# A change to a kernel

A Trainium2 kernel in Tile. Each change is traced through the code before it is run; then its result is given, and at the end why.

## The inputs

From the reference program:

~~~python
D_MODEL = 1024
BATCH = 1
SEQ = 256
DEPTH = 2
N_MIXERS = 2
N_A_LAYERS = (DEPTH + 1) // 2
N_B_LAYERS = DEPTH // 2
EPS = 1e-6
D_FF = ((8 * D_MODEL // 3 + 127) // 128) * 128
A_DK = 128
A_DV = 128
A_HEADS = D_MODEL // A_DK
A_CONV = 4
A_CHUNK = 64
B_HD = 64
B_HEADS = D_MODEL // B_HD
B_KV_HEADS = 4
B_WINDOW = 128
B_BLOCK = 128
DEPTH_2 = 1
HEAD_DIM = 64
ATTN_Q_HEADS = D_MODEL // (2 * HEAD_DIM)
ATTN_KV_HEADS = ATTN_Q_HEADS // 4
ATTN_GROUP = ATTN_Q_HEADS // ATTN_KV_HEADS
ATTN_WIDTH = ATTN_Q_HEADS * HEAD_DIM
KV_WIDTH = ATTN_KV_HEADS * HEAD_DIM
WINDOW = 128
BLOCK = 128
ROPE_THETA = 500000.0
ROT_DIM = HEAD_DIM // 4
RWKV_HEADS = D_MODEL // (2 * HEAD_DIM)
RWKV_WIDTH = RWKV_HEADS * HEAD_DIM
DECAY_RANK = 64
ICLR_RANK = 64
GATE_RANK = 128
N_BRANCH = 2
D_FF_2 = 4 * D_MODEL
PLE_DIM = 256
NORM_EPS = 1e-6
GN_EPS = 64e-5
O_Q = 0
O_K = O_Q + ATTN_WIDTH
O_V = O_K + KV_WIDTH
O_RWKV = O_V + KV_WIDTH
O_GATE = O_RWKV + RWKV_COLS
_drawn_inputs = setup_inputs
def setup_inputs(seed=0):
    out = dict(first_inputs(seed))
    for name, value in second_inputs(seed + 1).items():
        if name != "x":
            out[name + "_2"] = value
    return out
def setup_inputs(seed=0):
    import zlib
    import numpy as np
    out = dict(_drawn_inputs(seed))
    spreads = {}
    factors = {'ffn1_norm': 3.741,
     'ffn2_norm': 4.946,
     'a_out_norm': 4.998,
     'b_sinks': 8.577,
     'q_norm_2': 8.0,
     'k_norm_2': 8.0,
     'sink_2': 8.0,
     'w2_2': 4.435,
     'k_k_2': 4.038,
     'k_a_2': 3.266,
     'lnx_w_2': 3.857,
     'lnx_b_2': 8.0,
     'norm_ple_2': 26.328,
     'b_b_in': 6.519,
     'b_b_out': 6.877}
    for name, (base, spread) in spreads.items():
        noise = np.random.default_rng([zlib.crc32(name.encode()), seed]).standard_normal(out[name].shape)
        drawn = base * np.exp(spread * noise) if base else spread * noise
        out[name] = __import__('jax').numpy.asarray(drawn.astype(out[name].dtype))
    for name, factor in factors.items():
        out[name] = (out[name] * factor).astype(out[name].dtype)
    return out
~~~

## The kernel

This version passes the check below. Parts that the changes do not touch are left out, as marked.

~~~python
from contextlib import ExitStack
from itertools import chain as chained
import numpy as np
import concourse.bass as bass
import concourse.tile as tile
from concourse import mybir
F32 = mybir.dt.float32
F32R = mybir.dt.float32r
AF = mybir.ActivationFunctionType
ALU = mybir.AluOpType
PSUM = bass.MemoryType.PSUM
P = 128
D = 1024
KT = D // P
NFF = 22
EPS = 1e-6
NEG = -1e30
VEC_COLS = {}
def _vec_layout():
    at = 0
    for name, n in (
        ("ffn1_0", 8), ("ffn1_1", 8), ("mix_0", 8), ("mix_1", 8), ("ffn2_0", 8), ("ffn2_1", 8),
        ("norm_mix", 8), ("norm_ffn", 8), ("norm_ple", 8), ("conv", 96), ("b_qk", 10),
        ("mu", 14), ("a0", 8), ("k_k", 4), ("k_a", 4), ("r_k", 8), ("final", 8),
        ("lnx_w", 4), ("lnx_b", 4), ("out_norm", 1),
    ):
        VEC_COLS[name] = (at, n)
        at += n
    return at
VEC_N = _vec_layout()
ROW_COLS = {}
def _row_layout():
    at = 0
    for name, n in (
        ("final", 1024), ("b_out", 1024), ("b_v", 256), ("dt", 8), ("A_log", 8),
        ("sinks_b", 16), ("sink_2", 8), ("w0", 1024),
        ("qk_norm", 128),
    ):
        ROW_COLS[name] = (at, n)
        at += n
    return at
ROW_N = _row_layout()
def _consts():
# ... lines 44 to 62 left out
    for d in range(2):
        m = np.zeros((P, 2, P), np.float32)
        for step in range(2):
# ... lines 66 to 70 left out
            m[:, step] = np.where(direct[None, :], at[:, None] <= at[None, :], at[:, None] < at[None, :])
        rw.append((f"m{d}", m.reshape(P, 2 * P)))
    groups["scan"] = rw
    half = 8
# ... lines 75 to 81 left out
        at = 0
# ... lines 83 to 87 left out
CONSTS, CONST_COLS = _consts()
def program(tc, a, out, stages=None):
    with ExitStack() as ctx:
        _program(ctx, tc, a, out, stages)
def _program(ctx, tc, a, out, stages):
    nc = tc.nc
    def on(name):
        return stages is None or name in stages
    cpool = ctx.enter_context(tc.tile_pool(name="const", bufs=1))
    wpool = ctx.enter_context(tc.tile_pool(name="weights", bufs=1))
    hpool = ctx.enter_context(tc.tile_pool(name="acts", bufs=1))
    psA = ctx.enter_context(tc.tile_pool(name="psA", bufs=4, space=PSUM))
    psB = ctx.enter_context(tc.tile_pool(name="psB", bufs=4, space=PSUM))
    def bank(pool=None):
        pool = pool or psB
        return pool.tile([P, 512], F32, tag="A" if pool is psA else "B", name="bank")
    x = [[cpool.tile([P, 512], F32, tag=f"x{h}{n}", name=f"x{h}{n}") for n in range(2)] for h in range(2)]
# ... lines 105 to 107 left out
    cst = {}
    def consts(pool, group):
        v = a["c_" + group]
        cst[group] = pool.tile(list(v.shape), F32, tag="c_" + group, name="c_" + group)
        nc.sync.dma_start(cst[group], v)
    consts(cpool, "base")
    vec = cpool.tile([P, VEC_N], F32, tag="vec", name="vec")
    nc.sync.dma_start(vec, a["vec"])
    def C(name):
        g, o, n = CONST_COLS[name]
        return cst[g][:, o:o + n]
    def V(name):
        o, n = VEC_COLS[name]
        return vec[:, o:o + n]
    def load_row(pool, name, tag=None):
        o, n = ROW_COLS[name]
        t = pool.tile([P, n], F32, tag=tag or "row_" + name, name="row_" + name)
        nc.sync.dma_start(t, a["rows"][0, o:o + n].partition_broadcast(P))
        return t
    ident, ones = C("ident"), C("ones")
    mhalf = cpool.tile([P, 16], F32, tag="mhalf", name="mhalf")
    nc.vector.memset(mhalf, -0.5)
    def weights(ap, pool=None, pieces=1):
        n = ap.shape[-1]
        raw = wpool.tile([P, n], F32, tag="raw", bufs=3, name="raw")
        nc.sync.dma_start(raw, ap)
        hi, lo = ((pool or wpool).tile([P, n], F32R, tag=t, bufs=5, name=t) for t in ("wh", "wl"))
        for i in range(pieces):
            c = slice(i * n // pieces, (i + 1) * n // pieces)
            nc.scalar.copy(hi[:, c], raw[:, c])
            nc.vector.tensor_tensor(lo[:, c], raw[:, c], hi.bitcast(F32)[:, c], ALU.subtract)
        return hi, lo
    def mm3(o, l, r, start, stop, **kw):
        nc.tensor.matmul(o, l[0], r[0], start=start, stop=False, **kw)
        nc.tensor.matmul(o, l[0], r[1], start=False, stop=False, **kw)
        nc.tensor.matmul(o, l[1], r[0], start=False, stop=stop, **kw)
    def mm(o, lhsT, rhs, start=True, stop=True, **kw):
        nc.tensor.matmul(o, lhsT, rhs, start=start, stop=stop, **kw)
    def rsqrt(o, in_, n):
        nc.gpsimd.tensor_tensor(o, in_, mhalf[:, :n], ALU.pow)
    def rsqrt_dve(o, in_, n):
        y, h, q = (hpool.tile([P, n], F32, tag=f"rsq{j}", bufs=2, name="rsq") for j in range(3))
        I32 = mybir.dt.int32
        nc.vector.tensor_scalar(y.bitcast(I32), in_.bitcast(I32), -0.5, 1597463007.0, ALU.mult, ALU.add)
        nc.vector.tensor_scalar(h, in_, -0.5, None, ALU.mult)
        for j in range(3):
            nc.vector.tensor_tensor(q, y, y, ALU.mult)
            nc.vector.tensor_tensor(q, q, h, ALU.mult)
            nc.vector.scalar_tensor_tensor(o if j == 2 else y, q, 1.5, y, ALU.add, ALU.mult)
    def split_act(src, n, tag="aT", bufs=3, scale=None, pool=None):
        hi, lo = ((pool or hpool).tile([P, n], F32R, tag=tag + t, bufs=bufs, name=tag) for t in "hl")
        if scale is None:
            nc.scalar.copy(hi, src)
            nc.vector.tensor_tensor(lo, src, hi.bitcast(F32), ALU.subtract)
        else:
            nc.scalar.activation(hi, src, AF.Copy, scale=scale)
            nc.vector.scalar_tensor_tensor(lo, src, scale, hi.bitcast(F32), ALU.mult, ALU.subtract)
        return hi, lo
    class norm_T:
        def __init__(self, wn):
            self.wn, self.t = wn, []
            self._half()
            close()
        def __len__(self):
            return KT
        def __getitem__(self, k):
            if k >= 3 and len(self.t) < KT:
                self._half()
            return self.t[k]
        def _half(self):
            for _ in range(KT // 4):
                ps, k0 = bank(), len(self.t)
                for q in range(2):
                    n, c = divmod(k0 + q, 4)
                    for h in range(2):
                        nc.tensor.transpose(ps[:, q * 256 + h * P:q * 256 + (h + 1) * P], x[h][n][:, c * P:(c + 1) * P], ident)
                for q in range(2):
                    hi = hpool.tile([P, 256], F32R, tag="hTh", bufs=8, name="hTh")
                    lo = hpool.tile([P, 256], F32R, tag="hTl", bufs=8, name="hTl")
                    src, w = ps[:, q * 256:(q + 1) * 256], self.wn[:, k0 + q:k0 + q + 1]
                    nc.scalar.activation(hi, src, AF.Copy, scale=w)
                    nc.vector.scalar_tensor_tensor(lo, src, w, hi.bitcast(F32), ALU.mult, ALU.subtract)
                    self.t.append((hi, lo))
    def norm_stats():
        st = hpool.tile([P, 8], F32, tag="nstat", bufs=2, name="nstat")
        for n in range(2):
            for h in range(2):
                junk = hpool.tile([P, 512], F32, tag="junk", bufs=1, name="junk")
                nc.scalar.activation(junk, x[h][n], AF.Square, accum_out=st[:, n * 2 + h:n * 2 + h + 1])
        nc.vector.tensor_tensor(st[:, 4:6], st[:, 0:2], st[:, 2:4], ALU.add)
        nc.vector.tensor_scalar(st[:, 4:6], st[:, 4:6], 1.0 / D, EPS, ALU.mult, ALU.add)
        rstd = hpool.tile([P, 2], F32, tag="rstd", bufs=2, name="rstd")
        rsqrt(rstd, st[:, 4:6], 2)
        return rstd
    def across(rstd):
        ps = bank()
        for h in range(2):
            dg = hpool.tile([P, P], F32, tag="dg", bufs=2, name="dg")
            nc.vector.tensor_scalar(dg, ident, rstd[:, h:h + 1], None, ALU.mult)
            mm(ps[:, h * P:(h + 1) * P], ones, dg)
        rb = hpool.tile([P, 256], F32, tag="rb", bufs=1, name="rb")
        nc.scalar.copy(rb, ps[:, :256])
        return rb
    def token_steps(hT, blocks, n, accs):
        per = 1024 // n
        for i, ap in enumerate(blocks):
            w = weights(ap)
            for q in range(per):
                k = per * i + q
                for h in range(2):
                    mm3(accs[h][:, :n], [t[:, h * P:(h + 1) * P] for t in hT[k]],
                        [t[:, q * n:(q + 1) * n] for t in w], k == 0, k == len(hT) - 1)
                    yield 3 * n / 2400, 0
    def token_major(hT, blocks, n, pool=None):
        accs = [bank(pool or psA) for _ in range(2)]
        for _ in token_steps(hT, blocks, n, accs):
            pass
        return accs
    def channel_steps(hT, ap, ps):
        w = weights(ap)
        for k in range(KT):
            mm3(ps, [t[:, k * P:(k + 1) * P] for t in w], hT[k], k == 0, k == KT - 1)
            yield 0.32, 0
    def channel_major(hT, ap, pool=None):
        ps = bank(pool)[:, :256]
        for _ in channel_steps(hT, ap, ps):
            pass
        return ps
    def weave(chains, fill=(), share=0.0, ahead=200, slack=1.0):
        fill = iter(fill)
        now, owed, left = 0.0, 0.0, [[0.0, i, c] for i, c in enumerate(chains)]
        while left:
            e = min(left, key=lambda e: e[:2])
# ... lines 241 to 258 left out
    class Residual:
        def __init__(self, total, scale=None, hold=3):
            self.acc = None
            self.total, self.scale, self.hold = total, scale, hold
            self.i, self.held = 0, []
        def _mms(self, i, aT, w, n):
            for h in range(2):
                mm3(self.acc[h][n], [t[:, h * P:(h + 1) * P] for t in aT],
                    [t[:, n * 512:(n + 1) * 512] for t in w], i == 0, i == self.total - 1)
        def add(self, aT, w):
            i = self.i
            self.i += 1
            if self.acc is None:
                self.acc = [[bank(psA) for _ in range(2)] for _ in range(2)]
            if i < self.total - self.hold:
                for n in range(2):
                    self._mms(i, aT, w, n)
                return
            self.held.append((i, aT, w))
            if self.i == self.total:
                self._half(0)
                opened.append(self)
        def _half(self, n):
            for e in self.held:
                self._mms(*e, n)
            for h in range(2):
                if self.scale is None:
                    nc.vector.tensor_tensor(x[h][n], self.acc[h][n], x[h][n], ALU.add)
                else:
                    sc = self.scale if isinstance(self.scale, float) else self.scale[:, h:h + 1]
                    nc.vector.scalar_tensor_tensor(x[h][n], self.acc[h][n], sc, x[h][n], ALU.mult, ALU.add)
    opened = []
    def close():
        while opened:
            opened.pop()._half(1)
    def ffn(w, wn, own, hold=4, at=2):
        hT = norm_T(wn)
        rb = None
        half = hpool.tile([P, 2], F32, tag="half", bufs=2, name="half")
        res = Residual(NFF, half, hold)
        pend = None
        for j in range(NFF):
            g, u, d = (weights(w[j, :, i * 1024:(i + 1) * 1024], own if i == 2 and j >= at else None, 2) for i in range(3))
            ps = bank()
            for k in range(KT):
                for i, t in enumerate((g, u)):
                    mm3(ps[:, i * 256:(i + 1) * 256], [z[:, k * P:(k + 1) * P] for z in t], hT[k],
                        k == 0 and i == 0, k == KT - 1, skip_group_check=True)
            if rb is None:
                rstd = norm_stats()
                nc.vector.tensor_scalar(half, rstd, 0.5, None, ALU.mult)
                rb = across(rstd)
            gs = hpool.tile([P, 256], F32, tag="gs", bufs=2, name="gs")
            nc.vector.tensor_tensor(gs, ps[:, 0:256], rb, ALU.mult)
            nc.scalar.activation(gs, gs, AF.Silu)
            av = hpool.tile([P, 256], F32, tag="av", bufs=2, name="av")
            nc.vector.tensor_tensor(av, ps[:, 256:512], gs, ALU.mult)
            if pend:
                res.add(*pend)
            pend = (split_act(av, 256, bufs=hold + 1, pool=own), d)
        res.add(*pend)
    q32 = [slice(32 * r, 32 * r + 32) for r in range(4)]
    def inverse_scratch(tl, nu):
        un = tl([nu, 136], "iun")
        nc.vector.tensor_copy(un, C("unit").unsqueeze(1).to_broadcast([P, nu, 136]))
        return un
    def tri_inverse(tl, Lc, off, nu, sign, unit, X, ydst=None):
        W = nu * 32
        uv = lambda y: y.rearrange("p (u s) -> p u s", u=nu)
        uf = lambda y: y.rearrange("p u s -> p (u s)")
        halves = lambda y: y.rearrange("p u (a s) -> p u a s", a=2)
        grid = lambda m: C(m).unsqueeze(1).unsqueeze(3).to_broadcast([P, nu, 2, 16])
        op = ALU.subtract if sign > 0 else ALU.add
        Lm, Ld = tl([nu, 32], "iLm"), tl([nu, 16], "iLd")
        nc.vector.tensor_tensor(halves(Lm), halves(Lc), grid("nhalf" if sign > 0 else "half"), ALU.mult)
        nc.vector.tensor_tensor(Ld, Lm[:, :, 0:16], Lm[:, :, 16:32], ALU.add)
        Yc = tl([nu, 16], "iYc")
        for k in range(16):
            o = k * (k + 1) // 2
            if k:
                row = tl([nu, 16], "irow", 3)[:, :, 0:k]
                nc.vector.stream_shuffle(row, Ld[:, :, 0:k], [i // 16 * 16 + k for i in range(32)])
                nc.vector.tensor_tensor(unit[:, :, o:o + k], row, Yc[:, :, 0:k], ALU.mult)
            nc.vector.tensor_reduce(Yc[:, :, k], unit[:, :, o:o + k + 1], mybir.AxisListType.X, ALU.add)
        Y, Xt = tl([nu, 32], "iY"), tl([nu, 32], "iX")
        nc.vector.tensor_tensor(halves(Y), Yc.unsqueeze(2).to_broadcast([P, nu, 2, 16]), grid("half"), ALU.mult)
        nc.vector.transpose(uf(Xt), uf(Y))
        yield 0, 14.0
        ps = bank()
        for u in range(nu):
            for r in q32:
                mm(ps[r, u * 32:u * 32 + 32], Lc[r, u], Y[r, u])
        T = tl([nu, 32], "iT")
        nc.vector.tensor_tensor(T, uv(ps[:, :W]), C("lev4").unsqueeze(1).to_broadcast([P, nu, 32]), ALU.mult)
        yield 0.15 * nu, 1.6
        ps = bank()
# ... lines 355 to 364 left out
        T = tl([nu, 32], "iT")
        ps = bank()
# ... lines 367 to 369 left out
        for l in low:
            nc.scalar.copy(T[l], uv(ps[l, :W]))
        for i, r in enumerate(q32):
            c = slice(i % 2 * 32, i % 2 * 32 + 32)
            nc.scalar.copy(X[r, :, c], Xt[r])
            if ydst:
                nc.scalar.copy(ydst(r)[:, :, c], Y[r])
        yield 0.08 * nu, 1.6
        ps = bank()
# ... lines 379 to 388 left out
    def deltanet():
        H, HG, HEAD_LAG = 8, 4, 9.5
        GATES_AT = (8,)
        SC = P ** -0.5
        hT = norm_T(V("mix_0"))
        with tc.tile_pool(name="delta", bufs=1) as dp:
            def tl(shape, tag, bufs=1, dt=F32):
                return dp.tile([P] + list(shape), dt, tag=tag, bufs=bufs, name=tag)
            def col(tag):
                return tl([2, H], "c_" + tag)
            def flat(t):
                return t.rearrange("p c h -> p (c h)")
# ... lines 401 to 403 left out
            dt, alog = (load_row(dp, n) for n in ("dt", "A_log"))
            wba = tl([KT * 16], "wba")
            nc.sync.dma_start(wba, a["a_w_ba"])
            consts(dp, "inv")
            wbah, wbal = tl([KT * 16], "wbah", dt=F32R), tl([KT * 16], "wbal", dt=F32R)
            nc.scalar.copy(wbah, wba)
            nc.vector.tensor_tensor(wbal, wba, wbah.bitcast(F32), ALU.subtract)
            beta, e, g, z, G, eG, kd, rq = (col(n) for n in ("beta", "e", "g", "z", "G", "eG", "kd", "rq"))
            tiles = [[tl([8, P], n, 2) for n in ("GA", "GL")] for gr in range(2)]
            rb = rstd = None
            decayed = []
            def setup():
                nonlocal rb, rstd
                pb = bank()
                for k in range(KT):
                    mm3(pb[:16, :256], [t[:, k * 16:(k + 1) * 16] for t in (wbah, wbal)], hT[k], k == 0, k == KT - 1)
                rstd = norm_stats()
                yield 2.6, 0
                if rb is None:
                    rb = across(rstd)
                baT = dp.tile([16, 256], F32, tag="baT", name="baT")
                nc.scalar.copy(baT, pb[:16, :256])
                yield 0.2, 0.8
                ps = bank()
                for c in range(2):
                    nc.tensor.transpose(ps[:, c * 16:(c + 1) * 16], baT[:, c * P:(c + 1) * P], ident[:16, :16])
                ba = tl([2, 16], "ba")
                for c in range(2):
# ... lines 432 to 449 left out
                yield 0.1, 3.0
                for gr, (GA, GL) in enumerate(tiles):
                    for c in range(2):
                        gt = tl([HG, P], ("S1", "qs")[c])
# ... lines 454 to 463 left out
                        yield 0.85, 2.0
                    decayed.append(gr)
            conv = V("conv").rearrange("p (t j) -> p t j", j=4)
            unit = inverse_scratch(tl, 8)
# ... lines 468 to 471 left out
            def project(h, i, dst):
                ps = bank(psA)[:, :256]
                nonlocal rb
                yield from channel_steps(hT, a["a_w_qkv"][h, i], ps)
                if rb is None:
                    rb = across(rstd)
                xp = tl([260], "xp", 2)
                nc.vector.memset(xp[:, 0:3], 0.0)
                nc.vector.tensor_tensor(xp[:, 3:259], ps, rb, ALU.mult)
                acc = tl([256], "cacc", 2)
                cw = conv[:, i * 8 + h]
# ... lines 483 to 488 left out
            groups = []
            for gr, (GA, GL) in enumerate(tiles):
                s = Group()
                groups.append(s)
                s.gr, s.A, s.L, s.K, s.Q, s.done = gr, GA, GL, [], [], [0, 0, 0]
                s.R = tl([8, P], "R", 2)
                s.kdt = tl([HG, P], "kdt", 2)
                s.b2e = tl([2, HG], "b2e", 2)
                s.rb = tl([2, HG], "rb", 2)
            def stream():
                late, t = [], 0.0
                def run(gen):
                    nonlocal t
                    for r in gen:
                        t += r[0]
                        yield r
                        while late and late[0][0] <= t and len(decayed) > late[0][2].gr:
                            f = late.pop(0)
                            f[1](*f[2:])
                            yield 0.8, 0
                todo = [(gr, i, hh) for gr, i in ((0, 1), (1, 1), (0, 2), (0, 0), (1, 2), (1, 0)) for hh in range(HG)]
                for n, (gr, i, hh) in enumerate(todo):
                    if n in GATES_AT:
                        yield from run(gates(GATES_AT.index(n)))
                    s, h = groups[gr], HG * gr + hh
                    dst = tl([2, P], "qkv"[i], (5, 8, 3)[i])
                    yield from run(project(h, i, dst))
                    late.append((t + HEAD_LAG, (queries, keys, values)[i], s, hh, h, dst))
                for n in range(2):
                    if zs[n] is None:
                        yield from run(gates(n))
                yield from outputs(0)
            def norms(y, pt, at):
                sq = tl([2, P], "sq", 2)
                nc.scalar.activation(sq, y, AF.Square)
                for c in range(2):
                    mm(pt[:, at + c:at + c + 1], sq[:, c], ones[:, 0:1])
                r = tl([2], "rn", 3)
                nc.vector.tensor_scalar(r, pt[:, at:at + 2], EPS, None, ALU.add)
                rsqrt(r, r, 2)
                return r
            def keys(s, hh, h, K):
                s.K.append(K)
                pt = bank()
                for c in range(2):
                    mm(pt[:, c * P:(c + 1) * P], K[:, c], K[:, c])
                nc.tensor.transpose(pt[:, 256:384], K[:, 0], ident)
                rk = norms(K, pt, 384)
                nc.vector.tensor_tensor(s.rb[:, :, hh], rk, beta[:, :, h], ALU.mult)
                b2 = tl([2], "b2", 2)
                nc.vector.tensor_tensor(b2, s.rb[:, :, hh], rk, ALU.mult)
                for c in range(2):
                    nc.vector.scalar_tensor_tensor(s.L[:, HG * c + hh], pt[:, c * P:(c + 1) * P], b2[:, c:c + 1],
# ... lines 542 to 545 left out
            def values(s, hh, h, vT):
                pt = bank()
                for c in range(2):
                    nc.tensor.transpose(pt[:, c * P:(c + 1) * P], vT[:, c], ident)
                for c in range(2):
                    nc.scalar.activation(s.R[:, HG * c + hh], pt[:, c * P:(c + 1) * P], AF.Copy, scale=s.rb[:, c, hh:hh + 1])
                s.done[2] += 1
            def queries(s, hh, h, Q):
                s.Q.append(Q)
                pt = bank()
                for c in range(2):
                    mm(pt[:, c * P:(c + 1) * P], s.K[hh][:, c], Q[:, c])
                r = norms(Q, pt, 256)
                nc.vector.tensor_scalar(rq[:, :, h], r, SC, None, ALU.mult)
                hv = s.A.rearrange("p (c e) s -> p c e s", c=2)[:, :, hh]
                nc.vector.tensor_tensor(hv, v3(pt[:, :256]), hv, ALU.mult)
                s.done[0] += 1
            def until(s, i):
                while s.done[i] < HG:
                    yield 0, 0.5
            def scales(s, c):
                ssq, m4 = tl([HG], "ssq", 2), tl([HG], "m4", 2)
                for h in range(HG):
                    junk = tl([P], "junk2")
                    nc.scalar.activation(junk, s.O[:, HG * c + h], AF.Square, accum_out=ssq[:, h:h + 1])
                rqp = rq[:, c, HG * s.gr:HG * s.gr + HG]
                nc.vector.tensor_tensor(m4, rqp, rqp, ALU.mult)
                nc.vector.tensor_tensor(m4, m4, ssq, ALU.mult)
                nc.vector.tensor_scalar(m4, m4, 1.0 / P, EPS, ALU.mult, ALU.add)
                rsqrt(m4, m4, HG)
                nc.vector.tensor_tensor(s.cs4[:, c], m4, rqp, ALU.mult)
            def chain(s):
# ... lines 578 to 580 left out
                for r in q32:
                    nc.scalar.copy(Lc[r], L4[r, :, r])
                X, Y = X64[gr], Yf[gr]
                lo, hi = slice(0, 64), slice(64, P)
                yield from tri_inverse(tl, Lc, lambda u, h, l: L4[h, u, l], 8, 1, unit, X,
                                       lambda r: Y[r, :, (lo if r.start < 64 else hi)])
                ps = bank()
                for u in range(8):
                    mm(ps[lo, u * 64:u * 64 + 64], L4[hi, u, lo], Y[hi, u, hi])
                T = tl([8, 64], "T128")
                nc.scalar.copy(T[lo], ps[lo].rearrange("p (u s) -> p u s", u=8))
                yield 0.9, 1.6
                ps = bank()
# ... lines 594 to 597 left out
                U = tl([8, P], "U")
# ... lines 599 to 601 left out
                def four(ps, l, r):
                    for h in range(HG):
                        mm(ps[:, hs[h]], l(h), r(h))
                    return vu(ps)
# ... lines 606 to 630 left out
            def gates(n):
                accs = [bank(psA) for _ in range(2)]
                yield from token_steps(hT, [a["a_w_z"][n, i] for i in range(4)], 512, accs)
                zs[n] = tl([2, HG, P], f"zs{n}")
                for h in range(2):
                    nc.scalar.activation(zs[n][:, h], vu(accs[h]), AF.Silu, scale=rstd[:, h:h + 1])
# ... lines 637 to 659 left out
    def sliding_window():
        hT = norm_T(V("mix_1"))
        with tc.tile_pool(name="swa", bufs=1) as sp:
            def tl(shape, tag, bufs=1, dt=F32):
                return sp.tile([P] + list(shape), dt, tag=tag, bufs=bufs, name=tag)
# ... lines 665 to 670 left out
            def project(t, dst):
                nonlocal rb, rstd
                ps = channel_major(hT, a["b_w_qk"][t], psA)
                if rb is None:
                    rstd = norm_stats()
                    rb = across(rstd)
                    for n in range(2):
                        for h in range(2):
                            nc.gpsimd.tensor_tensor(x[h][n], x[h][n], bo[:, n * 512:(n + 1) * 512], ALU.add)
                tmp = tl([256], "ptmp", 2)
                nc.vector.tensor_tensor(tmp, ps, rb, ALU.mult)
                nc.scalar.activation(dst, tmp, AF.Identity, bias=bqk[:, t:t + 1])
# ... lines 683 to 705 left out
            def turn(i, g, e, pr):
                pt = bank()
                for w in range(3):
                    nc.tensor.transpose(pt[:, w * P:(w + 1) * P], pr[:, w * P:(w + 1) * P], ident)
                prT = tl([384], "prT", 3)
                nc.vector.tensor_copy(prT, pt[:, :384])
                return i, g, e, prT
# ... lines 713 to 738 left out
            def advance(n1, n2):
                while len(q2) > n2:
                    values(*q2.pop(0))
                while len(q1) > n1:
                    q2.append(turn(*q1.pop(0)))
# ... lines 744 to 761 left out
    def sub_pool(name):
        pool = tc.tile_pool(name=name, bufs=1)
        class Sub:
            def __enter__(self):
                self.pool = pool.__enter__()
                return self
            def __exit__(self, *e):
                return pool.__exit__(*e)
            def __call__(self, shape, tag, bufs=1, dt=F32):
                return self.pool.tile([P] + list(shape), dt, tag=tag, bufs=bufs, name=tag)
        return Sub()
    def second_mixer():
        wc = hpool.tile([P, 8], F32, tag="wc", bufs=1, name="wc")
        nc.vector.tensor_tensor(wc, V("final"), V("norm_mix"), ALU.mult)
        fin = wpool.tile([P, D], F32, tag="raw", bufs=3, name="fin")
        nc.sync.dma_start(fin, a["rows"][0, 0:D].partition_broadcast(P))
        st = hpool.tile([P, 2, 2, 2], F32, tag="fstat", bufs=1, name="fstat")
        rs = hpool.tile([P, 4], F32, tag="rstd2", bufs=1, name="rstd2")
        r1, rstd = rs[:, 0:2], rs[:, 2:4]
        hT = norm_T(wc)
        def sums():
            for n in range(2):
                for h in range(2):
                    junk = hpool.tile([P, 512], F32, tag="junk", bufs=1, name="junk")
                    nc.scalar.activation(junk, x[h][n], AF.Square, accum_out=st[:, 0, n, h:h + 1])
            for n in range(2):
                for h in range(2):
                    nc.vector.tensor_tensor(x[h][n], x[h][n], fin[:, n * 512:(n + 1) * 512], ALU.mult)
                    junk = hpool.tile([P, 512], F32, tag="junk", bufs=1, name="junk")
                    nc.scalar.activation(junk, x[h][n], AF.Square, accum_out=st[:, 1, n, h:h + 1])
            ss = hpool.tile([P, 2, 2], F32, tag="fss", bufs=1, name="fss")
# ... lines 793 to 797 left out
        def finish_norm():
            for n in range(2):
                for h in range(2):
                    nc.scalar.activation(x[h][n], x[h][n], AF.Copy, scale=r1[:, h:h + 1])
# ... lines 802 to 808 left out
    omm = cpool.tile([P, 14], F32, tag="omm", name="omm")
    hmu = cpool.tile([P, 14], F32, tag="hmu", name="hmu")
    nc.vector.tensor_scalar(omm, V("mu"), -1.0, 1.0, ALU.mult, ALU.add)
    nc.vector.tensor_scalar(hmu, V("mu"), 0.5, None, ALU.mult)
    def mixer2_body(tl, hT, rstd, sums, finish_norm):
        NT = 4
        EH = float(np.exp(-0.5) / 2)
        sh = lambda tag, bufs: hpool.tile([P, 256], F32, tag=tag, bufs=bufs, name=tag)
# ... lines 817 to 841 left out
        def shifted(t, dst):
            ps = bank(psA)[:, :256]
            yield from channel_steps(hT, a["w_rwkv"][t], ps)
            if state["rb"] is None:
                state["rb"] = across(rstd)
            zp = tl([258], "zp", 2)
            nc.vector.memset(zp[:, 0:258:257], 0.0)
            nc.vector.tensor_tensor(zp[:, 1:257], ps, state["rb"], ALU.mult)
            zm, zn = sh("gs", 2), sh("av", 2)
            nc.scalar.activation(zm, zp[:, 1:257], AF.Copy, scale=omm[:, t:t + 1])
            nc.vector.tensor_tensor(zn, zp[:, 0:256], zp[:, 2:258], ALU.add)
            nc.vector.scalar_tensor_tensor(dst, zn, hmu[:, t:t + 1], zm, ALU.mult, ALU.add)
        def p_wa():
            wa = tl([256], "wa")
            yield from shifted(12, wa)
            nc.scalar.activation(wa[0:64], wa[0:64], AF.Tanh)
            state["wa"] = wa
        def p_gl():
            gl = tl([256], "gl")
            yield from shifted(13, gl)
            nc.scalar.activation(gl, gl, AF.Tanh, scale=0.5)
            nc.vector.tensor_scalar(gl, gl, 0.5, 0.5, ALU.mult, ALU.add)
            state["gl"] = gl
        def p_rkv(t, name):
            y = tl([256], "p_" + name, 2 if name != "v" else 1)
            yield from shifted(4 * "rkv".index(name) + t, y)
            state[name][t] = y
        outer, inner = slice(0, 4, 3), slice(1, 3)
        def rw_chain(t):
# ... lines 871 to 911 left out
            for d in range(2):
# ... lines 913 to 937 left out
                if d == 0:
                    BK = tl([2, 2, 4, 64], "BK")
                    AR = tl([1024], "qk")[:, 0:1024].rearrange("p (d m w s) -> p d m w s", d=2, m=2, w=4) if t == 2 else \
# ... lines 941 to 968 left out
            def chunk(M, d, i):
                c = i if d == 0 else 3 - i
                return flat(M[:, d, c // 2, 2 * (c % 2):2 * (c % 2) + 2])
# ... lines 972 to 1003 left out
            X = X64[t % 2]
            py = bank(psA)
            mm(py[:, 0:256], zero[:, 0:P], zero)
            S = tl([2, P], "S", 2)
            nc.gpsimd.memset(S, 0.0)
            hs = [slice(0, 64), slice(64, P)]
            for i in range(4):
# ... lines 1011 to 1014 left out
                UV = [tl([P], "UV", 4) for _ in range(2)]
# ... lines 1016 to 1021 left out
                if i > 0:
                    for d in range(2):
                        mm(pr[q[d], 0:P], chunk(AR, d, i)[:, q[d]], S[:, d], False, True, skip_group_check=True)
                R = tl([P], "R", 2)
                nc.scalar.copy(R, pr[:, 0:P])
                if i > 0:
                    for d in range(2):
                        mm(py[p[d], cs[d] // 2 * P:(cs[d] // 2 + 1) * P], chunk(AR, d, i)[:, p[d]], S[:, d], False, True,
                           skip_group_check=True)
                yield 0.6, 1.2
                pu = bank()
                for e in range(2):
                    for h in hs:
                        mm(pu[h, hs[e]], X[h, e * 4 + i], R[h, hs[e]])
                nc.vector.tensor_copy(UV[0][q[0]], pu[q[0], 0:P])
                nc.scalar.copy(UV[1][q[1]], pu[q[1], 0:P])
                yield 0.3, 1.2
                if i < 3:
                    pS = bank()
                    for e in range(2):
                        if i > 0:
                            mm(pS[hs[e], 0:P], ident[:, hs[e]], S[:, :, hs[e]], True, False, skip_group_check=True)
                        for d in range(2):
                            mm(pS[hs[e], d * 64:(d + 1) * 64], bkt[d][:, i, hs[e]], UV[d][:, hs[e]], i == 0, True,
                               skip_group_check=True)
                    for e in range(2):
                        nc.vector.tensor_tensor(S[hs[e], :, hs[e]], v2(pS[hs[e], 0:P]),
                                                sf[hs[e], i].unsqueeze(2).to_broadcast([64, 2, 64]), ALU.mult)
                for e in range(2):
                    for d in range(2):
                        mm(py[p[d], cs[d] // 2 * P + e * 64:cs[d] // 2 * P + e * 64 + 64], M[d][:, e, i, p[d]],
                           UV[d][:, hs[e]], False, True, skip_group_check=True)
                yield 0.9, 1.0
            state["rw"][t] = 2
# ... lines 1056 to 1075 left out
            yield 0, 3.5
            ps, pg = bank(), bank()
            for j, y in enumerate((bv, yn)):
                for m in range(2):
                    nc.tensor.transpose(ps[:, (2 * j + m) * P:(2 * j + m + 1) * P], y[:, m * P:(m + 1) * P], ident)
            mm(pg[:, 0:256], g2, state["gl"])
            o = sh("aTh", 3)
            nc.scalar.activation(o, ps[:, 256:512], AF.Identity, scale=V("lnx_w")[:, t:t + 1], bias=V("lnx_b")[:, t:t + 1])
            nc.vector.tensor_tensor(o, o, ps[:, 0:256], ALU.add)
            nc.vector.tensor_tensor(o, o, pg[:, 0:256], ALU.mult)
            sT[t] = split2(o)
            state["rw"][t] = 3
            yield 0.9, 0
        def split2(src):
            hi, lo = tl([256], "sTh", 4, F32R), tl([256], "sTl", 4, F32R)
            nc.scalar.copy(hi, src)
            nc.vector.tensor_tensor(lo, src, hi.bitcast(F32), ALU.subtract)
            return hi, lo
        qkv = {}
        def p_q():
            qkv["q"] = [bank(psA) for _ in range(2)]
            yield from token_steps(hT, [a["w_q"][0, i] for i in range(4)], 512, qkv["q"])
        def p_kv():
            qkv["kv"] = [bank(psA) for _ in range(2)]
            yield from token_steps(hT, [a["w_kv"][i] for i in range(2)], 256, qkv["kv"])
        sTa = []
        def gqa_chain():
# ... lines 1103 to 1112 left out
            for m in range(2):
# ... lines 1114 to 1118 left out
                nc.scalar.activation(v, qkv["kv"][m][:, 128:256], AF.Copy, scale=rs)
                vs.append(v)
                ss = tl([10], "qss", 2)
                for at, n in ((0, 8), (8, 2)):
                    sq = hpool.tile([P, 512], F32, tag="junk", bufs=1, name="junk")[:, :n * 64]
# ... lines 1124 to 1143 left out
                for t in range(4):
                    nc.tensor.transpose(ps[:, t * P:(t + 1) * P], qk[:, t * P:(t + 1) * P], ident)
                qt = big()
                nc.scalar.copy(qt, ps)
                qT.append(qt)
                ps = bank()
                nc.tensor.transpose(ps[:, 0:P], qk[:, 512:640], ident)
                nc.scalar.copy(kT[:, m * P:(m + 1) * P], ps[:, 0:P])
                yield 0.5, 0.5
            q1, q2 = [], []
# ... lines 1154 to 1167 left out
            def turn(m, hd, e, pr):
                ps = bank()
                for c in range(2):
                    nc.tensor.transpose(ps[:, c * P:(c + 1) * P], pr[:, c * P:(c + 1) * P], ident)
                prT = tl([256], "sTl", 4)
                nc.scalar.copy(prT, ps[:, 0:256])
                return m, hd, e, prT
            po, outs = {}, []
            def values(m, hd, e, prT):
# ... lines 1177 to 1180 left out
                if hd == 7:
# ... lines 1182 to 1188 left out
                    nc.vector.tensor_tensor(hx(o), hx(po[m]), den.unsqueeze(2).to_broadcast([P, 8, 64]), ALU.mult)
                    outs.append(o)
            todo = [(m, t, e) for m in range(2) for t in range(4) for e in range(2)]
            while todo or q1 or q2:
                if q2:
                    values(*q2.pop(0))
                if q1:
                    q2.append(turn(*q1.pop(0)))
                if todo:
                    q1.append(scores(*todo.pop(0)))
                yield 0.9, 1.2
            yield 0, 1.5
            for k in range(4):
                ps = bank()
                for m in range(2):
                    nc.tensor.transpose(ps[:, m * P:(m + 1) * P], outs[m][:, k * P:(k + 1) * P], ident)
                sTa.append(split2(ps[:, 0:256]))
                yield 0.2, 0.5
            state["gqa"] = True
        def block_steps(src, blocks, ps):
            for i, ap in enumerate(blocks):
                w = weights(ap)
                for q in range(4):
                    k = 4 * i + q
                    for h in range(2):
                        for j, (l, r) in enumerate(((0, 0), (0, 1), (1, 0))):
                            mm(ps[:, h * 256:(h + 1) * 256], src[k][l][:, h * P:(h + 1) * P], w[r][:, q * 256:(q + 1) * 256],
                               k == 0 and h == 0 and j == 0, k == len(src) - 1 and j == 2, skip_group_check=True)
                    yield 0.64, 0
        mg, gts = {}, {}
        def p_gate(br, nb, pool=psA, g=None):
            ps = bank(pool)
            for i, r in enumerate(block_steps(hT, [a["w_gate"][br * 4 + nb, i] for i in range(2)], ps)):
                yield r
                if (br, nb, i) == (0, 0, 4):
                    sums()
                    nc.vector.tensor_scalar(hrstd, rstd, 0.5, None, ALU.mult)
            if g is None:
                g = tl([512], "gt", 6)
            for h in range(2):
                nc.scalar.activation(g[:, h * 256:(h + 1) * 256], ps[:, h * 256:(h + 1) * 256], AF.Tanh, scale=hrstd[:, h:h + 1])
            gts[br, nb] = g
        def p_up(br, nb, pool=psA):
            ps = bank(pool)
            src = sTa if br == 0 else [sT[t] for t in range(NT)]
            yield from block_steps(src, [a["w_up_rwkv" if br else "w_up_attn"][nb]], ps)
            g = gts[br, nb]
            nc.vector.scalar_tensor_tensor(g, g, 1.0, ps, ALU.add, ALU.mult)
            if br == 0:
                mg[nb] = g
            else:
                nc.vector.tensor_tensor(mg[nb], mg[nb], g, ALU.add)
        def flag(gen, name):
            yield from gen
            state[name] = True
        state["kv"] = False
        attn_done = lambda: state["gqa"]
        merged = lambda: len(mg) == 4
# ... lines 1247 to 1254 left out
        def late_gate(nb):
            if not spare:
                spare.append(tl([1024], "qk"))
            return p_gate(1, nb, g=spare[0][:, (nb - 2) * 512:(nb - 1) * 512])
        tasks += [(lambda: merged() and state["rw"][2] > 1, lambda nb=nb: late_gate(nb)) for nb in (2, 3)]
        def stream():
            while tasks:
                j = next((j for j, (ok, _) in enumerate(tasks) if ok is None or ok()), None)
                if j is None:
                    yield 0.5, 0
                    continue
                yield from tasks.pop(j)[1]()
                state["up0"] = merged()
        weave([rw_chain(t) for t in range(NT)] + [gqa_chain()], stream(), share=0.25, ahead=150, slack=0.95)
        finish_norm()
        res = Residual(KT, 0.5)
        def out_tile(k):
            ps = bank()
            for h in range(2):
                at = h * 256 + k % 2 * P
                nc.tensor.transpose(ps[:, h * P:(h + 1) * P], mg[k // 2][:, at:at + P], ident)
            return split_act(ps[:, :256], 256), weights(a["w_out"][k])
        pend, k = [], 0
        for nb in range(4):
            if (1, nb) not in gts:
                for _ in p_gate(1, nb, psB):
                    pass
            for _ in p_up(1, nb, psB):
                pass
            while k < (2 * nb if nb < 3 else KT):
                if len(pend) > 1:
                    res.add(*pend.pop(0))
                pend.append(out_tile(k))
                k += 1
        for e in pend:
            res.add(*e)
    def ffn_relu2(own, hold=4):
        hT = norm_T(V("norm_ffn"))
        sq = hpool.tile([P, 2], F32, tag="half", bufs=2, name="half")
        res = Residual(32, sq, hold)
        pend = None
        for j in range(32):
            ps = channel_major(hT, a["w_ff1"][j])
            d = weights(a["w_ff2"][j], own if j > 1 else None)
            if j == 0:
                rstd = norm_stats()
                nc.vector.tensor_tensor(sq, rstd, rstd, ALU.mult)
            r = hpool.tile([P, 256], F32, tag="gs", bufs=2, name="gs")
            nc.scalar.activation(r, ps, AF.Relu)
            av = hpool.tile([P, 256], F32, tag="av", bufs=2, name="av")
            nc.vector.tensor_tensor(av, ps, r, ALU.mult)
            if pend:
                res.add(*pend)
            pend = (split_act(av, 256, bufs=hold + 1, pool=own), d)
        res.add(*pend)
    def ple_input(sp):
        pT = sp.tile([P, 512], F32, tag="pT", name="pT")
        nc.sync.dma_start(pT, a["pT"])
        return [split_act(pT[:, k * 256:(k + 1) * 256], 256, bufs=2, pool=sp) for k in range(2)]
    def ple(sp, pT):
        pw = {}
        def project(n):
            acc = token_major(pT, [a["w_ple"][n]], 512)
            for h in range(2):
                t = pw[h, n] = sp.tile([P, 512], F32, tag="pw", bufs=4, name="pw")
                nc.vector.tensor_copy(t, acc[h])
        project(0)
        hT = norm_T(V("norm_ple"))
        project(1)
        rstd = None
        for n in range(2):
            ws = [weights(a["w_ple_gate"][n, i]) for i in range(4)]
            accs = [bank(psA) for _ in range(2)]
            steps = [(k, h) for k in range(KT) for h in range(2)] if n == 0 else [(k, h) for h in range(2) for k in range(KT)]
            for k, h in steps:
                mm3(accs[h], [t[:, h * P:(h + 1) * P] for t in hT[k]],
                    [t[:, k % 2 * 512:(k % 2 + 1) * 512] for t in ws[k // 2]], k == 0, k == KT - 1)
            rstd = norm_stats() if rstd is None else rstd
            for h in range(2):
                for c in (slice(0, 256), slice(256, 512)):
                    g = sp.tile([P, 256], F32, tag="pg", bufs=4, name="pg")
                    nc.scalar.activation(g, accs[h][:, c], AF.Sigmoid, scale=rstd[:, h:h + 1])
                    nc.vector.tensor_tensor(g, g, pw[h, n][:, c], ALU.mult)
                    nc.vector.tensor_tensor(g, g, x[h][n][:, c], ALU.add)
                    nc.sync.dma_start(out[h * P:(h + 1) * P, n * 512 + c.start:n * 512 + c.stop], g)
    ring = lambda: tc.tile_pool(name="ffn", bufs=1)
    if on("f1_0"):
# ... lines 1342 to 1357 left out
    with tc.tile_pool(name="ple", bufs=1) as sp:
# ... lines 1359 to 1370 left out
def pack(inputs):
    A = {k: np.asarray(v) for k, v in inputs.items()}
    o = {"x": A["x"][0], **CONSTS}
    def tiles(w, n):
        K, N = w.shape
        return w.reshape(K // P, P, N // n, n).transpose(2, 0, 1, 3)
    def pieces(w, n, per):
        t = tiles(w, n)
        B, KK = t.shape[:2]
        return t.reshape(B, KK // per, per, P, n).transpose(0, 1, 3, 2, 4).reshape(B, KK // per, P, per * n)
    def glu(gu, down):
        g = np.stack([pieces(w, P, KT)[:, 0] for w in (gu[:, :NFF * P], gu[:, NFF * P:])], axis=2)
        return np.concatenate([g.reshape(NFF, P, 2 * D), down.reshape(NFF, P, D)], axis=2)
    for f in ("ffn1", "ffn2"):
        o[f + "_w"] = np.stack([glu(A[f + "_w_gu"][l], A[f + "_w_down"][l]) for l in range(2)])
    w = A["a_w_in"][0]
    o["a_w_qkv"] = pieces(w[:, :3072], P, KT)[:, 0].reshape(3, 8, P, D).transpose(1, 0, 2, 3)
    o["a_w_z"] = pieces(w[:, 3072:4096], 512, 2)
    o["a_w_ba"] = pieces(w[:, 4096:], 16, KT)[0, 0]
    o["a_w_out"] = A["a_w_out"][0].reshape(KT, P, D)
    w, b = A["b_w_in"][0], A["b_b_in"][0]
    order = [np.arange(64) + 64 * hd for i in range(2) for g in range(4) for hd in (8 * i + g, 8 * i + 4 + g)]
    qk = np.concatenate(order + [np.arange(1024, 1280)])
    o["b_w_qk"] = pieces(w[:, qk], P, KT)[:, 0]
    o["b_w_v"] = pieces(w[:, 1280:], 256, 4)[0]
    o["b_w_out"] = A["b_w_out"][0].reshape(KT, P, D)
    B = {k[:-2]: v for k, v in A.items() if k.endswith("_2")}
    w = B["w_in"][0]
    q2 = np.concatenate([np.arange(64) + 64 * hd for t in range(4) for hd in (t, 4 + t)])
    o["w_q"] = pieces(w[:, q2], 512, 2)
    o["w_kv"] = pieces(w[:, 512:768], 256, 4)[0]
    o["w_rwkv"] = pieces(w[:, 768:2560], P, KT)[:, 0]
    o["w_gate"] = pieces(w[:, 2560:], 256, 4)
    by_tile = lambda y: y.reshape(2, 64, 4, P).transpose(2, 1, 0, 3).reshape(4, 64, 256)
# ... lines 1405 to 1407 left out
    o["w_up_rwkv"] = pieces(B["w_up_rwkv"][0], 256, 4)[:, 0]
    o["w_out"] = B["w_out"][0].reshape(KT, P, D)
    o["w_ff1"] = pieces(B["w_ff1"][0], P, KT)[:, 0]
    o["w_ff2"] = B["w_ff2"][0].reshape(32, P, D)
    o["w_ple_gate"] = pieces(B["w_ple_gate"][0], 512, 2)
# ... lines 1413 to 1415 left out
    def put(name, v):
        at, n = VEC_COLS[name]
        vec[:, at:at + n] = v
    def cols(v):
        return v.reshape(-1, P).T
# ... lines 1421 to 1432 left out
    def putr(name, v):
        at, n = ROW_COLS[name]
        row[0, at:at + n] = v.reshape(-1)
# ... lines 1436 to 1446 left out
def kernel(**inputs):
    import concourse.bacc as bacc
    from concourse.bass_utils import run_bass_kernel_spmd
    nc = bacc.Bacc("TRN2", target_bir_lowering=False, num_devices=1)
    arrays, aps = {}, {}
    for name, v in pack(inputs).items():
        arrays[f"in_{name}_dram"] = v
        aps[name] = nc.dram_tensor(f"in_{name}_dram", v.shape, mybir.dt.from_np(v.dtype), kind="ExternalInput").ap()
    out = nc.dram_tensor("out_0_dram", (256, D), F32, kind="ExternalOutput").ap()
# ... lines 1456 to 1460 left out
~~~

## The check

Each version is built for the chip and then run in the instruction-level simulator with its race detector on. The run must end, and the outputs must be finite and agree with the reference within bounds. A version can fail by a data race, a semaphore race, a deadlock, NaN or inf, wrong values, a read of memory that it has not written, or a refusal by the build. The simulator fills memory that was never written with NaN and refuses most reads of bytes that still belong to an earlier tile. Tile gives a tile its slot at its first write; tiles of one tag take their slots in the order in which the code first writes them, while other ready work may be reordered; a deadlock over slots is found when the kernel is built. The race detector takes semaphore waits and drains, with what follows from them, as order. Queue order serves between TensorE's matmuls and transposes, except in the row-tile case below; on another engine it does not order a compute instruction's write after an earlier compute instruction's read, whatever the distance. It also counts as data races, when nothing orders them, two engines on one PSUM bank and 32-partition quadrant, reads included; two matmuls from different row tiles of one tiling mode into one bank and quadrant; and two Pool instructions in which different Q7 cores both read or both write the same 16 partitions, the cores being counted from each operand's start partition. A wait on an engine's compute instruction covers its earlier compute instructions. Most reads of SBUF or PSUM bytes last written under another tensor's name are refused, padding included.

## Change 1, to the kernel above

~~~diff
--- before.py
+++ after.py
@@ -141,6 +141,11 @@
         nc.tensor.matmul(o, l[0], r[0], start=start, stop=False, **kw)
         nc.tensor.matmul(o, l[0], r[1], start=False, stop=False, **kw)
         nc.tensor.matmul(o, l[1], r[0], start=False, stop=stop, **kw)
+    def mm2(o, l, both, start, stop):
+        nc.tensor.matmul(o, l[0], both, start=start, stop=False, skip_group_check=True)
+        nc.tensor.matmul(o[:, 0:256], l[1], both[:, 0:256], start=False, stop=stop, skip_group_check=True)
+    def fold(t, o):
+        nc.vector.tensor_tensor(t, o[:, 0:256], o[:, 256:512], ALU.add)
     def mm(o, lhsT, rhs, start=True, stop=True, **kw):
         nc.tensor.matmul(o, lhsT, rhs, start=start, stop=stop, **kw)
     def rsqrt(o, in_, n):
@@ -165,7 +170,7 @@
         return hi, lo
     class norm_T:
         def __init__(self, wn):
-            self.wn, self.t = wn, []
+            self.wn, self.t, self.both = wn, [], []
             self._half()
             close()
         def __len__(self):
@@ -174,6 +179,9 @@
             if k >= 3 and len(self.t) < KT:
                 self._half()
             return self.t[k]
+        def pair(self, k):
+            self[k]
+            return self.both[k]
         def _half(self):
             for _ in range(KT // 4):
                 ps, k0 = bank(), len(self.t)
@@ -182,8 +190,9 @@
                     for h in range(2):
                         nc.tensor.transpose(ps[:, q * 256 + h * P:q * 256 + (h + 1) * P], x[h][n][:, c * P:(c + 1) * P], ident)
                 for q in range(2):
-                    hi = hpool.tile([P, 256], F32R, tag="hTh", bufs=8, name="hTh")
-                    lo = hpool.tile([P, 256], F32R, tag="hTl", bufs=8, name="hTl")
+                    both = hpool.tile([P, 512], F32R, tag="hT", bufs=8, name="hT")
+                    hi, lo = both[:, 0:256], both[:, 256:512]
+                    self.both.append(both)
                     src, w = ps[:, q * 256:(q + 1) * 256], self.wn[:, k0 + q:k0 + q + 1]
                     nc.scalar.activation(hi, src, AF.Copy, scale=w)
                     nc.vector.scalar_tensor_tensor(lo, src, w, hi.bitcast(F32), ALU.mult, ALU.subtract)
@@ -299,20 +308,21 @@
         pend = None
         for j in range(NFF):
             g, u, d = (weights(w[j, :, i * 1024:(i + 1) * 1024], own if i == 2 and j >= at else None, 2) for i in range(3))
-            ps = bank()
-            for k in range(KT):
-                for i, t in enumerate((g, u)):
-                    mm3(ps[:, i * 256:(i + 1) * 256], [z[:, k * P:(k + 1) * P] for z in t], hT[k],
-                        k == 0 and i == 0, k == KT - 1, skip_group_check=True)
+            pg, pu = bank(), bank()
+            for t, o in ((g, pg), (u, pu)):
+                for k in range(KT):
+                    mm2(o, [z[:, k * P:(k + 1) * P] for z in t], hT.pair(k), k == 0, k == KT - 1)
             if rb is None:
                 rstd = norm_stats()
                 nc.vector.tensor_scalar(half, rstd, 0.5, None, ALU.mult)
                 rb = across(rstd)
             gs = hpool.tile([P, 256], F32, tag="gs", bufs=2, name="gs")
-            nc.vector.tensor_tensor(gs, ps[:, 0:256], rb, ALU.mult)
+            fold(gs, pg)
+            nc.vector.tensor_tensor(gs, gs, rb, ALU.mult)
             nc.scalar.activation(gs, gs, AF.Silu)
             av = hpool.tile([P, 256], F32, tag="av", bufs=2, name="av")
-            nc.vector.tensor_tensor(av, ps[:, 256:512], gs, ALU.mult)
+            fold(av, pu)
+            nc.vector.tensor_tensor(av, av, gs, ALU.mult)
             if pend:
                 res.add(*pend)
             pend = (split_act(av, 256, bufs=hold + 1, pool=own), d)
@@ -1294,15 +1304,18 @@
         res = Residual(32, sq, hold)
         pend = None
         for j in range(32):
-            ps = channel_major(hT, a["w_ff1"][j])
+            ps, w = bank(), weights(a["w_ff1"][j])
+            for k in range(KT):
+                mm2(ps, [t[:, k * P:(k + 1) * P] for t in w], hT.pair(k), k == 0, k == KT - 1)
+            av = hpool.tile([P, 256], F32, tag="av", bufs=2, name="av")
+            fold(av, ps)
             d = weights(a["w_ff2"][j], own if j > 1 else None)
             if j == 0:
                 rstd = norm_stats()
                 nc.vector.tensor_tensor(sq, rstd, rstd, ALU.mult)
             r = hpool.tile([P, 256], F32, tag="gs", bufs=2, name="gs")
-            nc.scalar.activation(r, ps, AF.Relu)
-            av = hpool.tile([P, 256], F32, tag="av", bufs=2, name="av")
-            nc.vector.tensor_tensor(av, ps, r, ALU.mult)
+            nc.scalar.activation(r, av, AF.Relu)
+            nc.vector.tensor_tensor(av, av, r, ALU.mult)
             if pend:
                 res.add(*pend)
             pend = (split_act(av, 256, bufs=hold + 1, pool=own), d)
~~~

### Trace

1. The diff, in order.
   - `mm2` and `fold` are new. `mm2` issues one 512-column matmul of `l[0]` and one 256-column matmul of `l[1]` into the same bank. `fold` is a VectorE add of the two halves of a bank.
   - `norm_T` gains a list `both` and a method `pair`. The tags `hTh` and `hTl` (8 slots of 256 F32R each) become one tag `hT` (8 slots of 512).
   - `ffn` takes two psB banks `pg` and `pu`, runs the g loop and then the u loop, and folds each into `gs` or `av` before the multiplies.
   - `ffn_relu2` takes a psB bank through `mm2`, folds it into `av`, then applies Relu and the multiply from SBUF.

2. The arithmetic of `mm2`. The old `mm3` summed l0·r0, l0·r1 and l1·r0. The new pair puts l0·r0 in columns 0:256 and l0·r1 in 256:512, then adds l1·r0 into 0:256. Their sum is the same three terms. `both` holds hi in 0:256 and lo in 256:512, so the halves agree with this.

3. Does the accumulation start properly? At k=0 `start=True` goes with the 512-column write: 512 fp32 = 2048 bytes, one whole bank over 128 partitions. It clears the bits, overwrites everything and sets the bits. The second matmul adds into 0:256. At k=1..7 both accumulate. At k=7 `stop=True` is only on columns 0:256. By the Trainium skill's account of PSUM, the last-matmul flag has no observable effect on the chip, and `skip_group_check=True` is given on both calls. Each group owns its bank, so no foreign start clears it. Moving width 512 is legal. Values in PSUM are right.

4. Does `pair` return the right tile? `__init__` calls `_half`: KT // 4 = 2 trips of two, so `t` and `both` each hold 4 entries, from `x[h][0]`. At k=0,1,2 `self[k]` returns at once. At k=3, `k >= 3 and len(self.t) < KT` runs `_half` again: k0 = 4 and 6, `divmod` gives n=1 with c=0..3, and `both` reaches 8. `both[3]` is hT tile 3; k=7 gives the last. In the u loop all 8 are present. `close()` ran in `__init__`, so `x[h][1]` was updated before the second half reads it.

5. Do the tag and its space hold? 8 × 512 × 4 = 16384 bytes per partition, against 2 × 8 × 256 × 4 = 16384. No growth. A next norm's tile 0 waits for the last readers of the previous one, which precede it in code. Both halves of each tile are written (ScalarE hi, VectorE lo) before any matmul reads all 512 columns, and `self.t` still gives two 256-column operands to `channel_steps`, `token_steps`, `ple` and `block_steps`. `hi.bitcast(F32)` is now on a slice; `rsqrt_dve` has the same form for `in_`, though its callers are not printed. Any use of the old tags in left-out lines is not visible.

6. Can psB with 4 slots deadlock in `ffn`? First writes at j=0 run: two transpose banks, `pg` at k=0, two transpose banks at k=3, `pu`, then the bank of `across`. The transpose banks are freed by ScalarE and VectorE copies that depend on nothing later. At `across`, `pg` and `pu` are live, and the four transpose banks are done or finishing. Live count: 2 plus 1, under 4. If the slot of `across` had to be that of `pg`, its release would be `fold(gs, pg)`, which needs neither `rb` nor the bank of `across`; yet it comes after `across` in code. VectorE's work in between is the two `dg` scalings, which need only `rstd` and `dg` slots. The second `dg` has its own of 2 slots. No cycle shows. From j=1 two banks per trip rotate through four, with two trips in flight.

7. Is there a bank race? `fold(gs, pg)` reads `pg` after the 16 matmuls; PE then writes `pu`, another bank. Tile orders accesses by bank within a tensor. No pair is left open. `gs` and `av` are read and written in place by VectorE and ScalarE with tracked dependencies, and Relu writes `gs` from `av` before the multiply overwrites `av`.

8. Are the operands of `fold` legal? The line is `nc.vector.tensor_tensor(t, o[:, 0:256], o[:, 256:512], ALU.add)`. `o` is `pg`, `pu` or `ps`, each from `bank()`, whose pool is `space=PSUM`. So in0 is PSUM and in1 is PSUM. The Trainium skill's page on PSUM says a VectorE instruction may take at most one tensor input from PSUM; given two, the second is read as zeros with no error. The listed exceptions (pointer scalars and the match pairs) do not cover an elementwise add.

9. Does the printed kernel have such an instruction elsewhere, so that this could be taken as accepted? `Residual._half` pairs `acc` with `x`; the old `av` line pairs `ps` with `gs`; `queries` pairs `pt` with `hv`; `p_up` pairs `g` with `ps`; the o lines in the mixer pair `o` with `ps`, then `pg`. Each has one PSUM tensor and one in SBUF. `fold` is the first with two. It stands on every trip of `ffn` and `ffn_relu2`, whatever the schedule.

10. What does the violation become? It is a static property of the operands' memories, visible when the instruction is made or verified. If a builder check catches it, the kernel is refused before any run. If none does, the machine rule gives gs = l0·r0 + l1·r0 with l0·r1 lost: a small low-part term, which may or may not exceed the bounds. The skill does not say whether the builder checks this.

11. Weighing. The matmul grouping, `pair`, slots, bank order and tile reuse all close. The one fault is the double PSUM input of `fold`, certain on every schedule and met first at build. Refusal of the kernel is the forecast. Behind it come wrong values from the zeroed second input, and a pass if the builder and simulator both permit the add as written.

Verdict before the run: the build refuses it (chance of passing: 13 in 100).

### Result

The version was refused by the build.

~~~text
AssertionError: tensor_tensor: in0 and in1 cannot both be in PSUM; an instruction reads at most one non-scalar input from PSUM (copy one to SBUF first)
  line 91, in program: _program(ctx, tc, a, out, stages)
  line 1356, in _program: ffn(a["ffn1_w"][0], V("ffn1_0"), own)
  line 320, in ffn: fold(gs, pg)
  line 148, in fold: nc.vector.tensor_tensor(t, o[:, 0:256], o[:, 256:512], ALU.add)
~~~

## Trying a fix

Step 8 found this fault: the message's in0 and in1 are `o[:, 0:256]` and `o[:, 256:512]` of `pg`, both PSUM, at line 148. One half must reach SBUF first; `t` can hold it, and mending `fold` covers all three calls.

~~~diff
--- before.py
+++ after.py
@@ -146,5 +146,6 @@
         nc.tensor.matmul(o[:, 0:256], l[1], both[:, 0:256], start=False, stop=stop, skip_group_check=True)
     def fold(t, o):
-        nc.vector.tensor_tensor(t, o[:, 0:256], o[:, 256:512], ALU.add)
+        nc.vector.tensor_copy(t, o[:, 256:512])
+        nc.vector.tensor_tensor(t, o[:, 0:256], t, ALU.add)
     def mm(o, lhsT, rhs, start=True, stop=True, **kw):
         nc.tensor.matmul(o, lhsT, rhs, start=start, stop=stop, **kw)
~~~

The copy reads one PSUM half, and the add takes one PSUM and one SBUF input. `t` is an existing F32 tile of 256 columns, so no space is added, and both instructions stay on VectorE with a tracked dependency. Two risks remain: columns 256:512 never receive `stop=True`, and left-out lines may still use the old `hTh` and `hTl` tags. Neither looks likely to fail, so a pass is expected. Chance of passing: 80 in 100.

The patched version passed the check.

The pass confirms that the forecast's two risks, the missing `stop=True` on columns 256:512 and left-out uses of the old tags, did not fail the check; the second was a guess at left-out lines. The patch cures the fault and adds no cross-engine hand-over. It adds one VectorE instruction per `fold`. The patched version was not run on a chip.

## Why change 1 failed

The builder lets an instruction read at most one non-scalar input from PSUM, and the Trainium skill's PSUM page gives the same limit for VectorE. Before the change `mm3` summed all three products in one 256-column region, so no two PSUM regions had to be joined and each multiply paired one PSUM region with an SBUF tile. After the repair all three products are still summed.

On a chip. The build refuses this version, so no program exists and nothing reaches a chip.

The trace in hindsight. The forecast was right. Step 8 decided it, by tracing `o` to `space=PSUM` and applying the one-input limit. The result settles the doubt of step 10: the builder does check the operands. The pass of the patched version bears out steps 2 to 7 for the check.

To carry over. When a change adds or alters a VectorE instruction with two tensor inputs, trace each tensor input to its pool, and check that at most one of them is in PSUM; pointer scalars do not count.
